# A change to a kernel

A Trainium2 kernel in Tile for eight cores. Each change is traced through the code before it is run; then its result is given, and at the end why.

## The reference

~~~python
import jax, jax.numpy as jnp
from jax import lax
import numpy as np
D_MODEL = 2048
BATCH = 1
SEQ = 256
DEPTH = 1
CHUNK = 64
GLA_HEADS = 4
GLA_V = D_MODEL // 2
GLA_DV = GLA_V // GLA_HEADS
GLA_DK = GLA_DV // 2
GLA_QK = GLA_HEADS * GLA_DK
GLA_LOWRANK = 16
GLA_TAU = 16.0
CONV_WIDTH = D_MODEL // 2
CONV_K = 3
D_FF = 11 * D_MODEL // 4
EPS = 1e-6
SPLITS = (GLA_QK, GLA_QK, GLA_V, GLA_V, GLA_LOWRANK,
          CONV_WIDTH, CONV_WIDTH, CONV_WIDTH, D_MODEL, D_MODEL)
N_IN = sum(SPLITS)
kernel_name = "hybrid_gla_shortconv_convffn_adaln"
def rmsnorm(x, g):
    xf = x.astype(jnp.float32)
    y = xf * lax.rsqrt(jnp.mean(xf * xf, axis=-1, keepdims=True) + EPS)
    return (y * g.astype(jnp.float32)).astype(x.dtype)
def causal_dwconv(x, w):
    k = w.shape[0]
    s = x.shape[1]
    xp = jnp.pad(x, ((0, 0), (k - 1, 0), (0, 0)))
    y = w[0] * xp[:, 0:s]
    for i in range(1, k):
        y = y + w[i] * xp[:, i:i + s]
    return y
def gla_chunked(q, k, v, log_a):
    b, s, h, dk = q.shape
    dv = v.shape[-1]
    nc = s // CHUNK
    def to_chunks(t):
        return t.reshape(b, nc, CHUNK, h, t.shape[-1]).transpose(1, 0, 3, 2, 4)
    def step(state, inp):
        q_c, k_c, v_c, a_c = inp
        cum = jnp.cumsum(a_c, axis=2)
        cum_end = cum[:, :, -1:, :]
        k_dec = k_c * jnp.exp(cum_end - cum)
        state = (jnp.exp(cum_end[:, :, 0, :])[..., None] * state
                 + jnp.einsum('bhld,bhle->bhde', k_dec, v_c))
        o_c = jnp.einsum('bhld,bhde->bhle', q_c, state)
        return state, o_c
    s0 = jnp.zeros((b, h, dk, dv), jnp.float32)
    _, o = lax.scan(step, s0, (to_chunks(q), to_chunks(k), to_chunks(v), to_chunks(log_a)))
    return o.transpose(1, 0, 3, 2, 4).reshape(b, s, h, dv)
def token_mixer(h, w_in, w_a2, b_a2, gla_norm_g, w_out_gla, conv_mix_w, w_out_conv, w_o):
    bsz, s, _ = h.shape
    split_idx = [int(i) for i in np.cumsum(SPLITS)[:-1]]
    q, k, v, r, lr, cb, cc, cx, ga, gb = jnp.split(h @ w_in, split_idx, axis=-1)
    log_a = jax.nn.log_sigmoid((lr @ w_a2 + b_a2).astype(jnp.float32)) / GLA_TAU
    heads = lambda t, d: t.astype(jnp.float32).reshape(bsz, s, GLA_HEADS, d)
    o = gla_chunked(heads(q, GLA_DK) * (GLA_DK ** -0.5), heads(k, GLA_DK),
                    heads(v, GLA_DV), heads(log_a, GLA_DK))
    o = rmsnorm(o, gla_norm_g).astype(h.dtype).reshape(bsz, s, GLA_V)
    y_a = (o * jax.nn.silu(r)) @ w_out_gla
    y_b = (cb * causal_dwconv(cc * cx, conv_mix_w)) @ w_out_conv
    m = jax.nn.sigmoid(ga) * y_a + jax.nn.sigmoid(gb) * y_b
    return m @ w_o
def channel_mixer(h, w_up, ffn_conv_w, w_down):
    gate, up = jnp.split(h @ w_up, 2, axis=-1)
    return (jax.nn.gelu(causal_dwconv(gate, ffn_conv_w)) * up) @ w_down
def setup_float32(seed: int = 0) -> dict:
    key = jax.random.key(0)
    ks = jax.random.split(key, 16)
    nrm = lambda k, shape, scale: jax.random.normal(k, shape, jnp.float32) * scale
    return {
        "x": nrm(ks[0], (BATCH, SEQ, D_MODEL), 1.0),
        "c": nrm(ks[1], (BATCH, D_MODEL), 1.0),
        "w_ada": nrm(ks[2], (DEPTH, D_MODEL, 6 * D_MODEL), 0.5 * D_MODEL ** -0.5),
        "b_ada": nrm(ks[3], (DEPTH, 6 * D_MODEL), 0.01),
        "norm_g": 1.0 + nrm(ks[4], (DEPTH, 4, D_MODEL), 0.05),
        "w_in": nrm(ks[5], (DEPTH, D_MODEL, N_IN), D_MODEL ** -0.5),
        "w_a2": nrm(ks[6], (DEPTH, GLA_LOWRANK, GLA_QK), GLA_LOWRANK ** -0.5),
        "b_a2": nrm(ks[7], (DEPTH, GLA_QK), 0.1),
        "gla_norm_g": 1.0 + nrm(ks[8], (DEPTH, GLA_DV), 0.05),
        "w_out_gla": nrm(ks[9], (DEPTH, GLA_V, D_MODEL), GLA_V ** -0.5),
        "conv_mix_w": nrm(ks[10], (DEPTH, CONV_K, CONV_WIDTH), 0.5),
        "w_out_conv": nrm(ks[11], (DEPTH, CONV_WIDTH, D_MODEL), CONV_WIDTH ** -0.5),
        "w_o": nrm(ks[12], (DEPTH, D_MODEL, D_MODEL), D_MODEL ** -0.5),
        "w_up": nrm(ks[13], (DEPTH, D_MODEL, 2 * D_FF), D_MODEL ** -0.5),
        "ffn_conv_w": nrm(ks[14], (DEPTH, CONV_K, D_FF), 0.5),
        "w_down": nrm(ks[15], (DEPTH, D_FF, D_MODEL), D_FF ** -0.5),
    }
def reference_float32(x, c, w_ada, b_ada, norm_g, w_in, w_a2, b_a2, gla_norm_g, w_out_gla,
              conv_mix_w, w_out_conv, w_o, w_up, ffn_conv_w, w_down):
    for l in range(DEPTH):
        mod = jax.nn.silu(c) @ w_ada[l] + b_ada[l]
        sh1, sc1, g1, sh2, sc2, g2 = [t[:, None, :] for t in jnp.split(mod, 6, axis=-1)]
        h = rmsnorm(x, norm_g[l, 0]) * (1.0 + sc1) + sh1
        y = token_mixer(h, w_in[l], w_a2[l], b_a2[l], gla_norm_g[l], w_out_gla[l],
                        conv_mix_w[l], w_out_conv[l], w_o[l])
        x = x + g1 * rmsnorm(y, norm_g[l, 1])
        h = rmsnorm(x, norm_g[l, 2]) * (1.0 + sc2) + sh2
        y = channel_mixer(h, w_up[l], ffn_conv_w[l], w_down[l])
        x = x + g2 * rmsnorm(y, norm_g[l, 3])
    return x
_drawn_inputs = setup_float32
def setup_float32(seed=0):
    import zlib
    import numpy as np
    out = dict(_drawn_inputs(seed))
    spreads = {}
    factors = {'b_ada': 3.39, 'b_a2': 7.13, 'gla_norm_g': 7.474}
    for name, (base, spread) in spreads.items():
        noise = np.random.default_rng([zlib.crc32(name.encode()), seed]).standard_normal(out[name].shape)
        drawn = base * np.exp(spread * noise) if base else spread * noise
        out[name] = __import__('jax').numpy.asarray(drawn.astype(out[name].dtype))
    for name, factor in factors.items():
        out[name] = (out[name] * factor).astype(out[name].dtype)
    return out
def setup_inputs():
    return {k: jnp.asarray(v).astype(jnp.bfloat16) for k, v in setup_float32(0).items()}
def reference(**inputs):
    out = reference_float32(**{k: v.astype(jnp.float32) for k, v in inputs.items()})
    return jax.tree.map(lambda v: v.astype(jnp.bfloat16), out)
~~~

## The kernel

This version passes the check below. Parts that the changes do not touch are left out, as marked.

~~~python
import numpy as np
import ml_dtypes
from concourse import bass, mybir
from concourse.expressions import smax
AF = mybir.ActivationFunctionType
OP = mybir.AluOpType
BF = mybir.dt.bfloat16
F32 = mybir.dt.float32
ET = mybir.EngineType
EIGHT = ("core_a", "core_b", "hbm")
G = [list(range(8))]
EPS = 1e-6
QS = 128.0 ** -0.25
# ... lines 14 to 29 left out
def kernel(tc, ins, outs):
    nc = tc.nc
    out = outs[0]
    V, A, P, T, SP = nc.vector, nc.scalar, nc.gpsimd, nc.tensor, nc.sync
# ... lines 34 to 40 left out
    pid = SP.partition_id()
    t4 = smax(pid - 4, 0)
    j4 = pid % 4
    c4 = pid // 4
# ... lines 45 to 49 left out
    def load(o, i, depth=4, after=None):
        d = SP.dma_start(out=o, in_=i)
        if len(loads) >= depth:
            tc.add_manual_dep(d.ins, loads[-depth].ins.name, DEP, reason="in flight")
        if after is not None:
            tc.add_manual_dep(d.ins, after.ins.name, DEP, reason="yield to an exchange")
        loads.append(d)
        return d
    wada = ins["w_ada"][0].rearrange("(t p) n -> p t n", p=128)
    win = ins["w_in"][0].rearrange("(t p) n -> p t n", p=128)
# ... lines 60 to 65 left out
    H = (0, 1)
# ... lines 67 to 72 left out
    ):
        cst = sb.tile([128, 393], BF, name="cst")
# ... lines 75 to 77 left out
        msk = sb.tile([128, 2], F32, name="msk")
        wa2 = sb.tile([17, 128], BF, name="wa2")
        ones = sb.tile([128, 128], BF, name="ones")
        epsT = sb.tile([128, 1], F32, name="epsT")
        ident = cst[:, 0:128]
# ... lines 83 to 85 left out
        A.dma_start(out=Q[:], in_=ins["c"][0].rearrange("(r p) -> r p", p=128))
        A.dma_start(out=cst[:], in_=cst_d[:])
        A.preload_act_table_set("natural_log_exp_and_others")
        bada = ins["b_ada"][0].rearrange("(j n) -> j n", j=6)
        P.dma_start(out=P6[3:9, 0:256], in_=bada[:, bass.ds(pp * 256, 256)])
        P.dma_start(out=P6[13:17, 0:256], in_=ins["norm_g"][0][:, bass.ds(pp * 256, 256)])
        P.dma_start(out=P6[9:12, 0:256], in_=ins["conv_mix_w"][0][:, bass.ds(tp_ * 256, 256)])
        P.dma_start(out=P6[12:13, 0:256], in_=ins["gla_norm_g"][:, :])
        P.dma_start(out=P6[0:3, :], in_=ins["ffn_conv_w"][0])
        P.dma_start(out=msk[:], in_=msk_d[bass.ds(pp, 1)].rearrange("a p m -> (a p) m"))
        P.dma_start(out=wa2[0:16, :], in_=ins["w_a2"][0][:, bass.ds(jp * 128, 128)])
        P.dma_start(out=wa2[16:17, :], in_=ins["b_a2"][:, bass.ds(jp * 128, 128)])
        P.dma_start(out=btt[:], in_=btt_d[:])
        xt = [sb.tile([128, 2048], BF, name=f"xt{h}", tag=f"xt{h}") for h in H]
        ada1 = sb.tile([128, 16, 2, 256], BF, name="ada1", tag="ada")
        wlr = sb.tile([128, 16, 16], BF, name="wlr")
# ... lines 102 to 104 left out
        wz2, wz3, wz1, wga, wgb = wza[:, :, 0], wza[:, :, 1], wzb[:, :, 0], wzb[:, :, 1], wzc
        wout = sb.tile([128, 2, 8, 256], BF, name="wout", tag="wout")
        wob = sb.tile([128, 2, 2048], BF, name="wob", tag="wob")
        xsb = sb.tile([128, 2, 256], BF, name="xsb")
        for h in H:
            for q in range(2):
                load(xt[h][64 * q : 64 * q + 64, :], x[128 * h + 64 * q : 128 * h + 64 * q + 64, :])
        for k in range(0, 16, 4):
            for j in range(2):
# ... lines 114 to 130 stand in the diff
        def params():
            pt = acc.tile([128, 6, 18], BF, name="pt", tag="acc")
            for b in range(6):
                w = 128 if b < 5 else 64
                T.transpose(pt[0:w, b, 0:17], P6[:, 128 * b : 128 * b + w], ident[0:17, 0:17])
# ... lines 136 to 142 stand in the diff
        mg3 = sb.tile([128, 256], F32, name="mg3")
        og_all = [sb.tile([128, 8, 2, 128], BF, name=f"oga{h}", tag=f"oga{h}") for h in H]
        ypt = [sb.tile([128, 2048], BF, name=f"ypt{h}") for h in H]
        yr = [sb.tile([128, 2048], BF, name=f"yr{h}", tag=f"yr{h}") for h in H]
        h2g = [sb.tile([128, 8, 2, 128], BF, name=f"h2g{h}") for h in H]
        ypt2 = ypt
        def ag(c, sem, dst, src, pat="R p f -> S p R f", **kw):
            inc = c.remote_dma_broadcast_einops(dst, src, remote_sem=sem, repeat=pat, **kw)
            c.wait_inc(sem, inc, acquire=[dst])
        def a2a(c, sem, dst, src):
            inc = c.remote_dma_broadcast_einops(dst, src, remote_sem=sem, rearrange="R (S t) f -> S (R t) f")
            c.wait_inc(sem, inc, acquire=[dst])
        def warm(n):
            wj = gsp.tile([128, 128], F32, name="wj", tag="gs")
            for _ in range(n):
                T.matmul(wj[:], ident, ident, start=True, stop=True)
        def fold(src, name):
            yp = acc.tile([128, 256], F32, name=f"yp{name}", tag="acc")
            for b in range(8):
                T.matmul(yp[:], cst[:, 265 - b : 393 - b], src[:, 256 * b : 256 * b + 256], start=b == 0, stop=b == 7)
            return yp
        hT = sb.tile([128, 16, 256], BF, name="hT", tag="hT")
        def xstat(h):
# ... lines 166 to 169 left out
            V.scalar_tensor_tensor(junk[:, 1, :], xt[h][:, 1024:2048], 1.0, xt[h][:, 1024:2048], OP.mult, OP.mult, accum_out=rx[:, 1:2])
            V.tensor_tensor(r[:], rx[:, 0:1], rx[:, 1:2], OP.add)
            A.activation(r[:], r[:], AF.Ln, scale=1.0 / 2048, bias=epsT[:])
            A.activation(r[:], r[:], AF.Exp, scale=-0.5)
            return r
        def xscale(h, r):
            V.tensor_scalar(xt[h][:], xt[h][:], r[:], None, OP.mult)
        def xpose(h, q):
            tp = acc.tile([128, 4, 128], F32, name="tp", tag="acc")
            for b in range(4):
                c = 512 * q + 128 * b
                T.matmul(tp[:, b, :], xt[h][:, c : c + 128], ident, start=True, stop=True)
# ... lines 182 to 204 stand in the diff
            shared_outs=[mg1[:]],
            sems=1,
        ) as cc:
            sems = list(cc.sems)
            def matvec(dst, wt):
                for m in range(2):
                    for k in range(16):
                        T.matmul(dst[:, m : m + 1], wt[:, k, 128 * m : 128 * m + 128], sc[:, k], start=k == 0, stop=k == 15)
            mo1 = sb.tile([128, 2, 2], F32, name="mo1")
            bc1 = sb.tile([128, 2], F32, name="bc1")
            V.tensor_scalar(bc1[:], pT[:, 0:2, 4], 1.0, None, OP.add)
            for m in range(2):
                mo1d = V.tensor_scalar(mo1[:, 1, m : m + 1], mp[1][m][:], bc1[:, m : m + 1], pT[:, m, 13:14], OP.add, OP.mult)
                A.activation(mo1[:, 0, m : m + 1], mp[0][m][:], AF.Identity, bias=pT[:, m, 3:4])
            ag(cc, sems[0], mg1[:], mo1[:].rearrange("p j m -> p (j m)"))
            xpose(1, 2)
            xpose(1, 3)
            warm(14)
        with tc.collective(
            replica_groups=G,
            shared_outs=[mg2[:], mgb[:], og_all[0][:], og_all[1][:], yr[0][:], yr[1][:], h2g[0][:], h2g[1][:]],
# ... lines 226 to 254 stand in the diff
                    A.activation(hT[:, k, :], hT[:, k, :], AF.Identity, scale=a_s, bias=b_s)
                else:
                    (P if k % 8 == 7 else V).tensor_scalar(hT[:, k, :], hT[:, k, :], a_s, b_s, OP.mult, OP.add)
            def proj(dst, wt, c0):
                for k in range(16):
                    T.matmul(dst, wt[:, k, c0 : c0 + 128], hT[:, k, :], start=k == 0, stop=k == 15)
            def proj2(wt, name):
                zp = acc.tile([128, 2, 256], F32, name=name, tag="acc")
                for m in range(2):
                    proj(zp[:, m, :], wt, 128 * m)
                return zp
            z1 = sb.tile([128, 2, 256], BF, name="z1")
            z2 = sb.tile([128, 2, 256], BF, name="z2")
            ece = sb.tile([128, 4], F32, name="ece")
            kd = sb.tile([128, 2, 128], BF, name="kd")
            vt = sb.tile([128, 2, 2, 128], BF, name="vt")
            st = sb.tile([128, 4, 256], F32, name="st", tag="st")
            stb = sb.tile([128, 4, 256], BF, name="stb")
            u = sb.tile([128, 2, 258], BF, name="u")
            V.memset(u[:, :, 0:2], 0.0)
            sr = sb.tile([128, 2, 256], BF, name="sr")
            cv = sb.tile([128, 2, 256], F32, name="cv")
# ... lines 277 to 359 stand in the diff
                sp_ = gsp.tile([128, 256], F32, name="sp_", tag="gs")
                T.matmul(sp_[:], kd[p, h, :], vt[p, h].rearrange("p m d -> p (m d)"), start=True, stop=True)
                if q == 0:
                    V.tensor_copy(st[:, q, :], sp_[:])
# ... lines 364 to 376 stand in the diff
                    T.matmul(ssp[:], ones[:], sq[:, m, :], start=m == 0, stop=m == 1)
                A.activation(ro[:, 0, :], ssp[:], AF.Ln, scale=1.0 / 256, bias=epsT[:])
                A.activation(ro[:], ro[:], AF.Exp, scale=-0.5)
                for h in H:
                    hc = hcs[h]
# ... lines 382 to 406 stand in the diff
                for i in range(2):
                    yab = acc.tile([128, 2, 128], F32, name="yab", tag="acc")
                    for m in range(2):
                        for k in range(8):
                            T.matmul(yab[:, m, :], wout[:, i, k, 128 * m : 128 * m + 128], og_all[h][:, 4 * i + k // 2, k % 2, :], start=k == 0, stop=k == 7)
                    V.tensor_tensor(sg[:, i, :, hc], sg[:, i, :, hc], yab[:], OP.mult)
                V.tensor_tensor(mT[h][:], sg[:, 0, :, hc], sg[:, 1, :, hc], OP.add)
            def mixb(h, hooks={}):
                for n in range(4):
                    wp = acc.tile([128, 512], F32, name="wp", tag="acc")
                    for k in range(2):
                        T.matmul(wp[:], mT[h][:, k, :], wob[:, k, 512 * n : 512 * n + 512], start=k == 0, stop=k == 1)
                    if n % 2:
                        V.tensor_copy(ypt[h][:, 512 * n : 512 * n + 512], wp[:])
                    else:
                        A.copy(ypt[h][:, 512 * n : 512 * n + 512], wp[:])
                    if n in hooks:
                        hooks[n]()
                a2a(cc, sems[4 + h], yr[h][:], ypt[h][:])
            x1 = [sb.tile([128, 256], F32, name=f"x1{h}") for h in H]
            def mida(h):
                yp = fold(yr[h], f"y{h}")
# ... lines 429 to 437 stand in the diff
                T.matmul(sp[:], btt[:], ss[:], start=True, stop=True)
# ... lines 439 to 448 stand in the diff
                A.activation(junk[:], x1[h][:], AF.Square, accum_out=ss[:])
                S["x", h] = ss
            def midt(h):
                S["r2", h] = rs2(S["x", h], f"x{h}")
            def midc(h):
                h2 = sb.tile([128, 256], BF, name=f"h2{h}")
                V.tensor_scalar(h2[:], x1[h][:], S["r2", h][:], None, OP.mult)
                tp = trp.tile([128, 2, 128], F32, name="h2p", tag="tr")
                for m in range(2):
                    T.matmul(tp[:, m, :], h2[:, 128 * m : 128 * m + 128], ident, start=True, stop=True)
                h2t = sb.tile([128, 2, 128], BF, name=f"h2t{h}")
                V.tensor_copy(h2t[:].rearrange("p m (b t) -> p m b t", b=8), tp[:].rearrange("p m (t b) -> p m b t", b=8))
                S["h2t", h] = h2t
            def rows(src, n, name):
                hi = sb.tile([128, n, 16], BF, name=f"hi{name}")
                lo = sb.tile([128, n, 16], BF, name=f"lo{name}")
                bc = src.to_broadcast([128, n, 16])
                V.tensor_copy(hi[:], bc)
                V.tensor_tensor(lo[:], bc, hi[:], OP.subtract)
                def go():
                    rp = gsp.tile([16, n, 128], F32, name=f"rp{name}", tag="gs")
                    for i in range(n):
                        T.matmul(rp[:, i, :], hi[:, i, :], ident, start=True, stop=False)
                        T.matmul(rp[:, i, :], lo[:, i, :], ident, start=False, stop=True)
# ... lines 473 to 477 left out
            wug = sb.tile([128, 16, 448], BF, name="wug", tag="zb")
            wuu = sb.tile([128, 16, 448], BF, name="wuu", tag="zc")
            for g in range(2):
                for k in range(0, 16, 4):
                    load(wu0[:, k : k + 4, g, :], wup[:, k : k + 4, bass.ds(pid * 704 + 5632 * g, 256)], depth=3)
            for g, t in enumerate((wug, wuu)):
                for k in range(0, 16, 2):
# ... lines 485 to 512 stand in the diff
            ada3 = sb.tile([128, 16, 256], BF, name="ada3", tag="wout")
            for k in range(0, 16, 4):
                load(ada3[:, k : k + 4, :], wada[:, k : k + 4, bass.ds(pid * 256 + 5 * 2048, 256)], depth=4)
            wda = sb.tile([128, 6, 1024], BF, name="wda", tag="ada")
            wdc = sb.tile([128, 6, 512], BF, name="wdc", tag="adab")
            wdd = sb.tile([128, 6, 512], BF, name="wdd", tag="wob")
            wdload(0, wda, 0)
            wdload(1, wda, 512)
            wdload(2, wdc, 0)
            wdload(3, wdd, 0)
            wd = [wda[:, :, 0:512], wda[:, :, 512:1024], wdc[:], wdd[:]]
            midc(0)
            ag(cc, sems[7], h2g[0][:], S["h2t", 0][:], "R p m f -> S p R m f")
            warm(8)
            gs = sb.tile([128, 6, 258], BF, name="gs")
            V.memset(gs[:, :, 0:2], 0.0)
            aT = [sb.tile([128, 6, 128], BF, name=f"aT{h}") for h in H]
            fw = pT
            h2mt = sb.tile([128, 16, 256], BF, name="h2m", tag="hT")
            h2m = [h2mt[:, :, 128 * h : 128 * h + 128] for h in H]
            def modulate(h):
                for k in range(16):
                    src = h2g[h][:, :, k % 2, 16 * (k // 2) : 16 * (k // 2) + 16]
                    a_s, b_s = mgb[:, k // 2, 2 + k % 2 : 3 + k % 2], mgb[:, k // 2, k % 2 : k % 2 + 1]
                    dst = h2m[h][:, k, :].rearrange("p (r t) -> p r t", r=8)
                    if k % 8 in (1, 4, 6):
                        A.activation(dst, src, AF.Identity, scale=a_s, bias=b_s)
                    else:
                        (P if k % 8 == 7 else V).tensor_scalar(dst, src, a_s, b_s, OP.mult, OP.add)
            def up(dst, wt, col, h):
                for k in range(16):
                    T.matmul(dst, wt[:, k, col : col + 128], h2m[h][:, k, :], start=k == 0, stop=k == 15)
            def upf(f, h):
                gu = acc.tile([128, 2, 128], F32, name="gu", tag="acc")
                w = 128
                if f < 2:
                    up(gu[:, 0, :], wu0[:, :, 0], 128 * f, h)
                    up(gu[:, 1, :], wu0[:, :, 1], 128 * f, h)
# ... lines 551 to 555 left out
                else:
                    w = 64
                    up(gu[:, 0, :], wt[:].rearrange("p k g f -> p k (g f)"), 0, h)
                    ug = gu[64:128, 0, :]
                A.copy(gs[0:w, f, 2 + 128 * h : 130 + 128 * h], gu[0:w, 0, :])
                cf = sb.tile([128, 128], F32, name="cf", tag="cf", bufs=3)
                A.activation(cf[0:w], gu[0:w, 0, :], AF.Copy, scale=fw[0:w, f, 2:3])
                o = 128 * h
                V.scalar_tensor_tensor(cf[0:w], gs[0:w, f, o + 1 : o + 129], fw[0:w, f, 1:2], cf[0:w], OP.mult, OP.add)
# ... lines 565 to 577 left out
            def fina(h):
                yp = fold(yr2[h], f"z{h}")
                S["z", h] = yp
                junk = sb.tile([128, 256], BF, name="junk2", tag="junk2")
                ss = sb.tile([128, 1], F32, name=f"ssz{h}")
                A.activation(junk[:], yp[:], AF.Square, accum_out=ss[:])
                t2 = sb.tile([128, 256], F32, name=f"t2{h}", tag=f"t1{h}")
                V.tensor_tensor(t2[:], yp[:], mg3[:], OP.mult)
                S["fin", h] = ss, t2
            def finb(h):
                ss, t2 = S["fin", h]
                r = sb.tile([128, 1], F32, name=f"rz{h}")
                sp = gsp.tile([128, 1], F32, name=f"spz{h}", tag="gs")
                T.matmul(sp[:], btt[:], ss[:], start=True, stop=True)
                A.activation(r[:], sp[:], AF.Ln, scale=1.0 / 2048, bias=epsT[:])
                A.activation(r[:], r[:], AF.Exp, scale=-0.5)
                of = sb.tile([128, 256], BF, name=f"of{h}")
                V.scalar_tensor_tensor(of[:], t2[:], r[:], x1[h][:], OP.mult, OP.add)
                S["of", h] = of
            def finc(h):
# ... lines 598 to 608 stand in the diff
            modulate(0)
            upf(0, 0)
            upf(1, 0)
            modulate(1)
            wt = sb.tile([128, 16, 2, 64], BF, name="wt")
            P.tensor_copy(wt[:, :, 0, :], wug[:, :, 384:448])
            P.tensor_copy(wt[:, :, 1, :], wuu[:, :, 384:448])
            for h in H:
                P.memset(aT[h][64:128, 5, :], 0.0)
            for t in (wda, wdc, wdd):
                P.memset(t[64:128, 5, :], 0.0)
# ... lines 620 to 623 left out
        ofg = [sb.tile([128, 2048], BF, name=f"ofg{h}", tag=f"oga{h}") for h in H]
        yr2 = [sb.tile([128, 2048], BF, name=f"yrb{h}", tag=f"xt{h}") for h in H]
        with tc.collective(
            replica_groups=G,
            shared_outs=[mg3[:], yr2[0][:], yr2[1][:], ofg[0][:], ofg[1][:]],
            sems=5,
        ) as cc:
            sems = list(cc.sems)
# ... lines 632 to 640 left out
            ag(cc, sems[0], mg3[:], moc[:].rearrange("t n f -> t (n f)"), "R t f -> S (t R) f")
# ... lines 642 to 646 left out
            a2a(cc, sems[1], yr2[0][:], ypt2[0][:])
# ... lines 648 to 657 left out
            a2a(cc, sems[2], yr2[1][:], ypt2[1][:])
# ... lines 659 to 662 left out
~~~

## The check

Each version is built for the chip and then run in the instruction-level simulator with its race detector on. The run must end, and the outputs must be finite and agree with the reference within bounds. A version can fail by a data race, a semaphore race, a deadlock, NaN or inf, wrong values, a read of memory that it has not written, or a refusal by the build. The simulator fills memory that was never written with NaN and refuses most reads of bytes that still belong to an earlier tile. Tile gives a tile its slot at its first write; tiles of one tag take their slots in the order in which the code first writes them, while other ready work may be reordered; a deadlock over slots is found when the kernel is built. The race detector takes semaphore waits and drains, with what follows from them, as order. Queue order serves between TensorE's matmuls and transposes, except in the row-tile case below; on another engine it does not order a compute instruction's write after an earlier compute instruction's read, whatever the distance. It also counts as data races, when nothing orders them, two engines on one PSUM bank and 32-partition quadrant, reads included; two matmuls from different row tiles of one tiling mode into one bank and quadrant; and two Pool instructions in which different Q7 cores both read or both write the same 16 partitions, the cores being counted from each operand's start partition. A wait on an engine's compute instruction covers its earlier compute instructions. Most reads of SBUF or PSUM bytes last written under another tensor's name are refused, padding included.

## Change 1, to the kernel above

~~~diff
--- before.py
+++ after.py
@@ -114,17 +114,19 @@
                 load(ada1[:, k : k + 4, j, :], wada[:, k : k + 4, bass.ds(pid * 256 + j * 2048, 256)])
         def winload(t, off, after=None):
             for k in range(0, 16, 4):
-                load(t[:, k : k + 4, :], win[:, k : k + 4, bass.ds(off, 256)], after=after if k > 8 else None)
+                load(t[:, k : k + 4, :], win[:, k : k + 4, bass.ds(off, 256)])
         qt = trp.tile([128, 16], BF, name="qt", tag="tr")
         T.transpose(qt[:], Q[:], ident[0:16, 0:16])
         cT = sb.tile([128, 16], F32, name="cT")
-        V.tensor_copy(cT[:], qt[:])
         ec = sb.tile([128, 16], F32, name="ec")
-        A.activation(ec[:], cT[:], AF.Exp, scale=-1.0)
-        V.tensor_scalar(ec[:], ec[:], 1.0, None, OP.add)
-        V.reciprocal(ec[:], ec[:])
         sc = sb.tile([128, 16, 1], BF, name="sc")
-        V.tensor_tensor(sc[:, :, 0], cT[:], ec[:], OP.mult)
+        dg = sb.tile([128, 2, 3, 128], BF, name="dg")
+        def silu_c():
+            V.tensor_copy(cT[:], qt[:])
+            A.activation(ec[:], cT[:], AF.Exp, scale=-1.0)
+            V.tensor_scalar(ec[:], ec[:], 1.0, None, OP.add)
+            V.reciprocal(ec[:], ec[:])
+            V.tensor_tensor(sc[:, :, 0], cT[:], ec[:], OP.mult)
         pT = sb.tile([128, 6, 17], F32, name="pT")
         gm = sb.tile([128, 2], F32, name="gm")
         cw = sb.tile([128, 2, 3], F32, name="cw")
@@ -136,7 +138,7 @@
             V.tensor_copy(pT[:, 0:5, :], pt[:, 0:5, 0:17])
             V.tensor_copy(pT[0:64, 5, :], pt[0:64, 5, 0:17])
             V.tensor_scalar(gm[:], pT[:, 0:2, 12], msk[:, 0:1], None, OP.mult)
-            V.tensor_scalar(cw[:], pT[:, 0:2, 9:12], msk[:, 1:2], 1.0 / QS, OP.mult, OP.mult)
+            V.tensor_scalar(cw[:], pT[:, 0:2, 9:12], msk[:, 1:2], None, OP.mult)
         mg1 = sb.tile([128, 8, 4], F32, name="mg1")
         mg2 = sb.tile([128, 256], F32, name="mg2")
         mgb = sb.tile([128, 8, 4], F32, name="mgb")
@@ -182,23 +184,25 @@
             eng = A.copy if q % 2 else V.tensor_copy
             eng(hT[:, 4 * q : 4 * q + 4, 128 * h : 128 * h + 128], tp[:])
         r0 = xstat(0)
+        silu_c()
         r1 = xstat(1)
         xscale(0, r0)
         xscale(1, r1)
-        for q in range(4):
-            xpose(0, q)
-        params()
         mp = [[(gsp, trp)[j].tile([128, 1], F32, name="mp1", tag=("gs", "tr")[j]) for m in range(2)] for j in range(2)]
         def mv1(g):
             for k in range(4 * g, 4 * g + 4):
                 for j in range(2):
                     for m in range(2):
-                        T.matmul(mp[j][m][:], ada1[:, k, j, 128 * m : 128 * m + 128], sc[:, k], start=k == 0, stop=k == 15)
+                        mm = T.matmul(mp[j][m][:], ada1[:, k, j, 128 * m : 128 * m + 128], sc[:, k], start=k == 0, stop=k == 15)
+            return mm
         mv1(0)
+        for q in range(4):
+            xpose(0, q)
+        mv1(1)
+        params()
         xpose(1, 0)
+        mv2d = mv1(2)
         xpose(1, 1)
-        mv1(1)
-        mv1(2)
         mv1(3)
         with tc.collective(
             replica_groups=G,
@@ -226,29 +230,30 @@
             sems=8,
         ) as cc:
             sems = [None] + list(cc.sems)
-            winload(wz2, j4 * 256 + c4 * (4112 - 1024) + 1024, after=mo1d)
+            for c in (1, 0):
+                for k in (0, 8):
+                    off = j4 * 128 + (t4 * 128 + c4 * 3088 if c == 0 else c4 * (3088 + 128 - 512) + 512)
+                    if c == 0 and k == 0:
+                        load(wlr[:], win[:, :, 3072:3088], after=mv2d)
+                    load(wz1[:, k : k + 8, 128 * c : 128 * c + 128], win[:, k : k + 8, bass.ds(off, 128)])
+            winload(wz2, j4 * 256 + c4 * (4112 - 1024) + 1024)
             winload(wz3, j4 * 256 + c4 * (5136 - 2048) + 2048)
-            load(wlr[:], win[:, :, 3072:3088])
-            for k in (0, 8):
-                load(wz1[:, k : k + 8, 0:128], win[:, k : k + 8, bass.ds(j4 * 128 + t4 * 128 + c4 * 3088, 128)])
-            for k in (0, 8):
-                load(wz1[:, k : k + 8, 128:256], win[:, k : k + 8, bass.ds(j4 * 128 + t4 * 128 + c4 * (3088 + 128 - 512) + 512, 128)])
             winload(wga, pid * 256 + 6160)
             winload(wgb, pid * 256 + 8208)
             for i, w in enumerate((wog, woc)):
                 for k in (0, 4):
                     load(wout[:, i, k : k + 4, :], w[:, k : k + 4, :])
-            for k in range(2):
-                for n in range(2):
+            for n in range(2):
+                for k in range(2):
                     load(wob[:, k, 1024 * n : 1024 * n + 1024], wo[:, k, 1024 * n : 1024 * n + 1024])
-            for h in H:
-                load(xsb[:, h, :], x[bass.ds(pid * 16 + h * 128, 16), :].rearrange("t (b f) -> (t b) f", b=8))
             ada2 = sb.tile([128, 16, 2, 256], BF, name="ada2", tag="ada")
             ada2b = sb.tile([128, 16, 256], BF, name="ada2b", tag="adab")
             ad2 = [ada2[:, :, 0], ada2[:, :, 1], ada2b]
             for j in range(3):
                 for k in range(0, 16, 4):
                     load(ad2[j][:, k : k + 4, :], wada[:, k : k + 4, bass.ds(pid * 256 + (j + 2) * 2048, 256)])
+                for h in H if j == 0 else ():
+                    load(xsb[:, h, :], x[bass.ds(pid * 16 + h * 128, 16), :].rearrange("t (b f) -> (t b) f", b=8))
             for k in range(16):
                 a_s, b_s = mg1[:, k // 2, 2 + k % 2 : 3 + k % 2], mg1[:, k // 2, k % 2 : k % 2 + 1]
                 if k % 8 in (1, 4, 6):
@@ -277,83 +282,77 @@
             sg = sb.tile([128, 2, 2, 256], F32, name="sg")
             lrT = sb.tile([17, 256], BF, name="lrT")
             V.memset(lrT[:], 1.0)
+            for m in range(2):
+                for d in range(3):
+                    V.tensor_scalar(dg[:, m, d, :], ident, cw[:, m, d : d + 1], None, OP.mult)
             S = {}
             def sigmoid(t):
                 A.activation(t, t, AF.Ln, bias=1.0)
                 A.activation(t, t, AF.Exp, scale=-1.0)
-            zp = proj2(wz2, "z2p")
-            A.copy(z2[:], zp[:])
-            z3p = acc.tile([128, 2, 256], F32, name="z3p", tag="acc")
-            proj(z3p[:, 0, :], wz3, 0)
-            vtp = trp.tile([128, 2, 2, 128], F32, name="vtp", tag="tr")
-            for h in H:
-                for m in range(2):
-                    T.matmul(vtp[:, h, m, :], z2[:, m, 128 * h : 128 * h + 128], ident, start=True, stop=True)
-            V.tensor_copy(vt[:], vtp[:])
-            proj(z3p[:, 1, :], wz3, 128)
             er = sb.tile([128, 2, 256], F32, name="er")
-            A.activation(er[:], z3p[:], AF.Exp, scale=-1.0)
             lrs = sb.tile([128, 2, 16], BF, name="lrs")
+            la1 = sb.tile([128, 2, 128], F32, name="la1")
+            la = sb.tile([128, 2, 128], BF, name="la")
+            zn = sb.tile([128, 2, 128], F32, name="zn")
+            dec = sb.tile([128, 2, 128], BF, name="dec")
+            sq = sb.tile([128, 2, 256], BF, name="sq")
+            og = sb.tile([128, 2, 256], F32, name="og")
+            ro = sb.tile([128, 1, 256], F32, name="ro")
+            ogb = sb.tile([128, 2, 256], BF, name="ogb")
+            hcs = [slice(0, 128), slice(128, 256)]
+            def projs(dst, wt, c0, steps={}, cols=slice(0, 256)):
+                for k in range(16):
+                    T.matmul(dst, wt[:, k, c0 : c0 + 128], hT[:, k, cols], start=k == 0, stop=k == 15)
+                    for f in steps.get(k, ()):
+                        f()
+            z1p = acc.tile([128, 2, 256], F32, name="z1p", tag="acc")
+            ktp = trp.tile([128, 2, 128], F32, name="ktp", tag="tr")
+            projs(z1p[:, 1, :], wz1, 128)
+            A.activation(z1[:, 1, :], z1p[:, 1, :], AF.Copy, scale=QS)
             for h in H:
                 lrp = gsp.tile([128, 16], F32, name="lrp", tag="gs")
                 for k in range(16):
                     T.matmul(lrp[:], hT[:, k, 128 * h : 128 * h + 128], wlr[:, k, :], start=k == 0, stop=k == 15)
                 V.tensor_copy(lrs[:, h, :], lrp[:])
-            V.tensor_tensor(u[:, :, 2:258], z2[:], z3p[:], OP.mult)
-            def conv(m):
-                V.tensor_scalar(cv[:, m, :], u[:, m, 2:258], cw[:, m, 2:3], None, OP.mult)
-                V.scalar_tensor_tensor(cv[:, m, :], u[:, m, 1:257], cw[:, m, 1:2], cv[:, m, :], OP.mult, OP.add)
-                V.scalar_tensor_tensor(cv[:, m, :], u[:, m, 0:256], cw[:, m, 0:1], cv[:, m, :], OP.mult, OP.add)
-            def srm(m):
-                V.scalar_tensor_tensor(sr[:, m, :], z3p[:, m, :], gm[:, m : m + 1], er[:, m, :], OP.mult, OP.mult)
-            z1p = acc.tile([128, 2, 256], F32, name="z1p", tag="acc")
-            lp = gsp.tile([16, 2, 128], F32, name="lp", tag="gs")
-            zz = gsp.tile([128, 2, 128], F32, name="zz", tag="gs")
-            sf = gsp.tile([128, 260], F32, name="sf", tag="gs")
-            la1 = sb.tile([128, 2, 128], F32, name="la1")
-            la = sb.tile([128, 2, 128], BF, name="la")
-            zn = sb.tile([128, 2, 128], F32, name="zn")
-            for k in range(16):
-                T.matmul(z1p[:, 0, :], wz1[:, k, 0:128], hT[:, k, :], start=k == 0, stop=k == 15)
-                if k == 4:
-                    for h in H:
-                        T.matmul(lp[:, h, :], lrs[:, h, :], ident, start=True, stop=True)
-                    V.tensor_copy(lrT[0:16, :], lp[:].rearrange("p h t -> p (h t)"))
-                if k == 10:
-                    for h in H:
-                        T.matmul(zz[:, h, :], lrT[:, 128 * h : 128 * h + 128], wa2[:], start=True, stop=True)
-            V.tensor_scalar(zn[:], zz[:], 0.0, None, OP.min)
-            V.scalar_tensor_tensor(la1[:], zn[:], 2.0, zz[:], OP.mult, OP.subtract)
-            A.activation(la1[:], la1[:], AF.Exp)
-            A.activation(la1[:], la1[:], AF.Ln, bias=1.0)
-            sigmoid(er[:])
-            conv(0)
-            V.tensor_tensor(la[:], zn[:], la1[:], OP.subtract)
-            conv(1)
-            for k in range(16):
-                T.matmul(z1p[:, 1, :], wz1[:, k, 128:256], hT[:, k, :], start=k == 0, stop=k == 15)
-                if k == 12:
-                    T.matmul(sf[:, 0:256], cst[:, 128:256], la[:].rearrange("p h d -> p (h d)"), start=True, stop=True)
-                    for h in H:
-                        T.matmul(sf[:, 256 + 2 * h : 258 + 2 * h], la[:, h, :], cst[:, 256:258], start=True, stop=True)
-            dec = sb.tile([128, 2, 128], BF, name="dec")
-            A.activation(dec[:], sf[:, 0:256].rearrange("p (h d) -> p h d", h=2), AF.Exp)
-            A.activation(ece[:], sf[:, 256:260], AF.Exp)
-            V.tensor_scalar(z1[:, 1, :], z1p[:, 1, :], QS, None, OP.mult)
-            A.activation(z1[:, 0, :], z1p[:, 0, :], AF.Copy, scale=QS)
-            gpa = acc.tile([128, 2, 256], F32, name="gpa", tag="acc")
-            gpb = acc.tile([128, 2, 256], F32, name="gpb", tag="acc")
-            op = acc.tile([128, 2, 256], F32, name="op", tag="acc")
-            ktp = trp.tile([128, 2, 128], F32, name="ktp", tag="tr")
-            sq = sb.tile([128, 2, 256], BF, name="sq")
-            og = sb.tile([128, 2, 256], F32, name="og")
-            ro = sb.tile([128, 1, 256], F32, name="ro")
-            ogb = sb.tile([128, 2, 256], BF, name="ogb")
-            hcs = [slice(0, 128), slice(128, 256)]
-            def s_kt():
+            def s_lp():
+                lp = gsp.tile([16, 2, 128], F32, name="lp", tag="gs")
+                for h in H:
+                    T.matmul(lp[:, h, :], lrs[:, h, :], ident, start=True, stop=True)
+                V.tensor_copy(lrT[0:16, :], lp[:].rearrange("p h t -> p (h t)"))
+            def s_zz():
+                zz = gsp.tile([128, 2, 128], F32, name="zz", tag="gs")
+                for h in H:
+                    T.matmul(zz[:, h, :], lrT[:, 128 * h : 128 * h + 128], wa2[:], start=True, stop=True)
+                V.tensor_scalar(zn[:], zz[:], 0.0, None, OP.min)
+                V.scalar_tensor_tensor(la1[:], zn[:], 2.0, zz[:], OP.mult, OP.subtract)
+                A.activation(la1[:], la1[:], AF.Exp)
+                A.activation(la1[:], la1[:], AF.Ln, bias=1.0)
+                V.tensor_tensor(la[:], zn[:], la1[:], OP.subtract)
+            def s_ktp():
                 for h in H:
                     T.matmul(ktp[:, h, :], z1[:, 1, 128 * h : 128 * h + 128], ident, start=True, stop=True)
+            def s_sf():
+                sf = gsp.tile([128, 260], F32, name="sf", tag="gs")
+                T.matmul(sf[:, 0:256], cst[:, 128:256], la[:].rearrange("p h d -> p (h d)"), start=True, stop=True)
+                for h in H:
+                    T.matmul(sf[:, 256 + 2 * h : 258 + 2 * h], la[:, h, :], cst[:, 256:258], start=True, stop=True)
+                A.activation(dec[:], sf[:, 0:256].rearrange("p (h d) -> p h d", h=2), AF.Exp)
+                A.activation(ece[:], sf[:, 256:260], AF.Exp)
                 V.tensor_tensor(kd[:], ktp[:], dec[:], OP.mult)
+            projs(z1p[:, 0, :], wz1, 0, {5: [s_lp], 11: [s_zz], 13: [s_ktp]})
+            A.activation(z1[:, 0, :], z1p[:, 0, :], AF.Copy, scale=QS)
+            z2p = acc.tile([128, 2, 256], F32, name="z2p", tag="acc")
+            projs(z2p[:, 0, :], wz2, 0)
+            A.copy(z2[:, 0, :], z2p[:, 0, :])
+            projs(z2p[:, 1, :], wz2, 128, {3: [s_sf]})
+            A.copy(z2[:, 1, :], z2p[:, 1, :])
+            vtp = trp.tile([128, 2, 2, 128], F32, name="vtp", tag="tr")
+            def s_vt():
+                for h in H:
+                    for m in range(2):
+                        T.matmul(vtp[:, h, m, :], z2[:, m, 128 * h : 128 * h + 128], ident, start=True, stop=True)
+                V.tensor_copy(vt[:, 0], vtp[:, 0])
+                A.copy(vt[:, 1], vtp[:, 1])
             def s_state(q):
                 h, c = q // 2, q % 2
                 p = slice(64 * c, 64 * c + 64)
@@ -364,13 +363,27 @@
                 else:
                     V.scalar_tensor_tensor(st[:, q, :], st[:, q - 1, :], ece[:, q : q + 1], sp_[:], OP.mult, OP.add)
                 A.copy(stb[:, q, :], st[:, q, :])
+            z3p = acc.tile([128, 2, 256], F32, name="z3p", tag="acc")
+            op = acc.tile([128, 2, 256], F32, name="op", tag="acc")
             def s_op(q):
                 for m in range(2):
                     T.matmul(op[:, m, 64 * q : 64 * q + 64], stb[:, q, 128 * m : 128 * m + 128], z1[:, 0, 64 * q : 64 * q + 64], start=True, stop=True)
+            projs(z3p[:, 0, :], wz3, 0, {5: [s_vt], 13: [lambda: s_state(0), lambda: s_state(1)]})
+            projs(z3p[:, 1, :], wz3, 128, {3: [lambda: s_state(2)], 6: [lambda: s_state(3)], 9: [lambda: s_op(0), lambda: s_op(1)]})
+            V.tensor_tensor(u[:, :, 2:258], z2[:], z3p[:], OP.mult)
+            A.activation(er[:], z3p[:], AF.Exp, scale=-1.0)
+            sigmoid(er[:])
+            for m in range(2):
+                V.scalar_tensor_tensor(sr[:, m, :], z3p[:, m, :], gm[:, m : m + 1], er[:, m, :], OP.mult, OP.mult)
+            def s_conv():
+                cvp = trp.tile([128, 2, 256], F32, name="cvp", tag="tr")
+                for m in range(2):
+                    for d in range(3):
+                        T.matmul(cvp[:, m, :], dg[:, m, d, :], u[:, m, d : d + 256], start=d == 0, stop=d == 2)
+                V.scalar_tensor_tensor(cv[:], cvp[:], 1.0 / QS, z1[:], OP.mult, OP.mult)
             def s_sq():
                 A.activation(sq[:], op[:], AF.Square)
                 V.tensor_tensor(og[:], op[:], sr[:], OP.mult)
-                V.tensor_tensor(cv[:], cv[:], z1[:], OP.mult)
             def s_ss():
                 ssp = gsp.tile([128, 256], F32, name="ssp", tag="gs")
                 for m in range(2):
@@ -382,25 +395,19 @@
                     V.tensor_tensor(og[:, :, hc], og[:, :, hc], ro[:, :, hc].to_broadcast([128, 2, 128]), OP.mult)
                     V.tensor_tensor(ogb[:, :, hc], og[:, :, hc], cv[:, :, hc], OP.add)
                     ag(cc, sems[1 + h], og_all[h][:], ogb[:, :, hc], "R p b t -> S p R b t")
-            steps = {
-                (0, 0, 3): [s_kt],
-                (0, 0, 8): [lambda: s_state(0), lambda: s_state(1)],
-                (0, 0, 15): [lambda: s_state(2)],
-                (0, 1, 2): [lambda: s_state(3), lambda: srm(0), lambda: srm(1)],
-                (0, 1, 5): [lambda: s_op(0), lambda: s_op(1)],
-                (0, 1, 10): [lambda: s_op(2), lambda: s_op(3), s_sq],
-                (1, 0, 3): [s_ss],
-            }
-            for g, (gp, wg) in enumerate(((gpa, wga), (gpb, wgb))):
-                for m in range(2):
-                    for k in range(16):
-                        T.matmul(gp[:, m, :], wg[:, k, 128 * m : 128 * m + 128], hT[:, k, :], start=k == 0, stop=k == 15)
-                        for f in steps.get((g, m, k), ()):
-                            f()
+            gpa = acc.tile([128, 2, 256], F32, name="gpa", tag="acc")
+            gpb = acc.tile([128, 2, 256], F32, name="gpb", tag="acc")
+            projs(gpa[:, 0, :], wga, 0, {0: [lambda: s_op(2), lambda: s_op(3), s_sq], 9: [s_conv], 12: [s_ss]})
+            projs(gpa[:, 1, :], wga, 128)
             A.activation(sg[:, 0], gpa[:], AF.Exp, scale=-1.0)
             sigmoid(sg[:, 0])
-            A.activation(sg[:, 1], gpb[:], AF.Exp, scale=-1.0)
-            sigmoid(sg[:, 1])
+            def gate_b(h):
+                A.activation(sg[:, 1, :, hcs[h]], gpb[:, :, hcs[h]], AF.Exp, scale=-1.0)
+                sigmoid(sg[:, 1, :, hcs[h]])
+            for m in range(2):
+                projs(gpb[:, m, 0:128], wgb, 128 * m, cols=hcs[0])
+            gate_b(0)
+            projs(gpb[:, 0, 128:256], wgb, 0, cols=hcs[1])
             mT = [sb.tile([128, 2, 128], BF, name=f"mT{h}") for h in H]
             def mixa(h):
                 hc = hcs[h]
@@ -429,9 +436,7 @@
                 junk = sb.tile([128, 256], BF, name="junk2", tag="junk2")
                 ss = sb.tile([128, 1], F32, name=f"ssy{h}")
                 A.activation(junk[:], yp[:], AF.Square, accum_out=ss[:])
-                t1 = sb.tile([128, 256], F32, name=f"t1{h}", tag=f"t1{h}")
-                V.tensor_tensor(t1[:], yp[:], mg2[:], OP.mult)
-                S["m", h] = ss, t1
+                S["m", h] = ss, yp
             def rs2(ss, name):
                 r = sb.tile([128, 1], F32, name=f"r{name}")
                 sp = gsp.tile([128, 1], F32, name=f"sp{name}", tag="gs")
@@ -439,10 +444,11 @@
                 A.activation(r[:], sp[:], AF.Ln, scale=1.0 / 2048, bias=epsT[:])
                 A.activation(r[:], r[:], AF.Exp, scale=-0.5)
                 return r
+            def midq(h):
+                S["r", h] = rs2(S["m", h][0], f"y{h}")
             def midr(h):
-                ss, t1 = S["m", h]
-                r = rs2(ss, f"y{h}")
-                V.scalar_tensor_tensor(x1[h][:], t1[:], r[:], xsb[:, h, :], OP.mult, OP.add)
+                V.scalar_tensor_tensor(x1[h][:], S["m", h][1][:], S["r", h][:], mg2[:], OP.mult, OP.mult)
+                V.tensor_tensor(x1[h][:], x1[h][:], xsb[:, h, :], OP.add)
             def mids(h):
                 junk = sb.tile([128, 256], BF, name="junk2", tag="junk2")
                 ss = sb.tile([128, 1], F32, name=f"ssx{h}")
@@ -485,28 +491,38 @@
                     load(t[:, k : k + 2, :], wup[:, k : k + 2, bass.ds(pid * 704 + 5632 * g + 256, 448)], depth=3 + g)
             mpa = gsp.tile([128, 2], F32, name="mpa", tag="gs")
             m2a = sb.tile([128, 2, 1], F32, name="m2a")
-            warm(18)
             mixa(0)
+            projs(gpb[:, 1, 128:256], wgb, 128, cols=hcs[1])
+            gate_b(1)
+            mixb(0)
+            mixa(1)
+            warm(8)
+            mixb(1)
+            warm(4)
+            mida(0)
+            warm(4)
+            midq(0)
             matvec(mpa, ad2[0])
             V.tensor_tensor(m2a[:, :, 0], mpa[:], pT[:, 0:2, 5], OP.add)
             V.tensor_tensor(m2a[:, :, 0], m2a[:, :, 0], pT[:, 0:2, 14], OP.mult)
             ra = rows(m2a[:], 2, "a")
-            mixb(0)
+            warm(4)
             moa = ra()
             ag(cc, sems[3], mg2[:], moa[:].rearrange("t n f -> t (n f)"), "R t f -> S (t R) f")
-            mixa(1)
+            mida(1)
+            warm(4)
+            midq(1)
+            midr(0)
+            mids(0)
             mpb = gsp.tile([128, 2, 2], F32, name="mpb", tag="gs")
             matvec(mpb[:, 0], ad2[1])
-            warm(4)
-            mida(0)
-            mixb(1, {1: lambda: midr(0), 3: lambda: mids(0)})
+            midt(0)
             matvec(mpb[:, 1], ad2[2])
             m2b = sb.tile([128, 2, 2], F32, name="m2b")
             V.tensor_tensor(m2b[:, 0, :], mpb[:, 0, :], pT[:, 0:2, 6], OP.add)
             V.scalar_tensor_tensor(m2b[:, 1, :], pT[:, 0:2, 7], 1.0, mpb[:, 1, :], OP.add, OP.add)
             V.tensor_tensor(m2b[:, 1, :], m2b[:, 1, :], pT[:, 0:2, 15], OP.mult)
             ag(cc, sems[6], mgb[:], m2b[:].rearrange("p j m -> p (j m)"))
-            midt(0)
             def wdload(n, t, c):
                 load(t[:, 0:5, c : c + 512], wdn[0:640, 512 * n : 512 * n + 512].rearrange("(t p) n -> p t n", p=128), depth=4)
                 load(t[0:64, 5, c : c + 512], wdn[640:704, 512 * n : 512 * n + 512], depth=4)
@@ -598,11 +614,8 @@
                 ag(cc, sems[3 + h], ofg[h][:], S["of", h][:], "R (t b) f -> S (R t) (b f)", sizes={"b": 8})
                 for q in range(2):
                     SP.dma_start(out=out[0, 128 * h : 128 * h + 128, 1024 * q : 1024 * q + 1024], in_=ofg[h][:, 1024 * q : 1024 * q + 1024])
-            mida(1)
-            warm(10)
             midr(1)
             mids(1)
-            warm(10)
             midt(1)
             midc(1)
             ag(cc, sems[8], h2g[1][:], S["h2t", 1][:], "R p m f -> S p R m f")
~~~

### Trace

1. Hunks in order.
 a. `winload` ignores `after`. The silu chain moves into `silu_c()`; `dg` [128,2,3,128] bf16 is new (1536 B per partition).
 b. `cw` loses its `1.0 / QS`.
 c. `mv1`, `xpose`, `params` are reordered; `mv2d` is the last matmul of `mv1(2)`; `silu_c()` follows `xstat(0)`.
 d. Loads: `wlr`, `wz1` come first, `wob` loops swap, `xsb` goes behind `ada2`'s first third.
 e. Mixer projections go z1, z2, z3, ga, gb; the convolution becomes matmuls into `cvp` (tag "tr"); `s_lp`..`s_sf` become steps.
 f. `gpb` is computed in column halves, with `gate_b`.
 g. `mida` keeps `yp` in PSUM instead of `t1`; `midr` is two V ops; `midq` is split off.
 h. Order of mixa, mixb, mida, and the sems[3] exchange changes; the last half of `gpb` is projected after `mixa(0)`.
 i. `mida(1)` leaves the tail.

2. Start-up. `T.transpose(qt[:], ...)` takes a "tr" slot; `V.tensor_copy(cT[:], qt[:])` now comes after `xstat(0)`'s V work, which uses only `xt`, `junk` and small tiles. `mv1(0)` first-writes two "gs" tiles and two "tr" tiles. If "tr" has two slots, the second needs `qt` released; that copy precedes it and needs nothing from `mv1`. `sc` also comes from that chain before any `mv1` matmul. `xpose` and `params` use tag "acc", so the four live `mp` tiles block nothing until `mo1`'s reads, and `warm(14)` comes after those. Each `mp` accumulates in its own tile, hence its own bank, so no `start` clears another open group's bits.

3. Does `load(wlr[:], ..., after=mv2d)` hold SP in a cycle? `mv1(2)` reads `ada1` for k = 8..11 and `sc`. `ada1`'s loads precede it on SP; `params`, ahead on TensorE, needs the Pool loads of `P6`. Nothing before `mv2d` needs a load behind `wlr`. No cycle. `mm` is bound by the loop before `return mm`.

4. Offsets. For c == 0: `j4 * 128 + (t4 * 128 + c4 * 3088)`; pid 0 gives 0, pid 5 gives 128+128+3088, as before. For c == 1: `j4*128 + c4*(3088+128-512) + 512`, as before. Both halves of `wz1` get k = 0..7 and 8..15. `for h in H if j == 0 else ()` parses as a conditional iterable, so `xsb` is loaded for both h, once.

5. The new convolution. `dg[:, m, d, :]` is `ident` times `cw[:, m, d]`, written by V after `params` wrote `cw`. Dropping `1.0 / QS` leaves a weight that came through bf16 times `msk`, so a 0/1 mask would make the bf16 diagonal exact; `msk`'s contents are in left-out lines. The matmul gives diag · `u[:, m, d : d + 256]`: d = 0 with tap 0, d = 2 with tap 2, which matches the removed `u[:, m, 2:258]` × `cw[..., 2:3]`. `u[:, :, 0:2]` is memset and the rest is written from `z2` × `z3p` before `s_conv`. Then `cvp * (1.0 / QS) * z1` equals the old product. One PSUM input, fp32 output in SBUF: legal. The group for m = 1 starts after m = 0 has finished; the Trainium skill's PSUM page says a first matmul clears bits, not data, so m = 0 survives.

6. Mixer banks. `z1p` is one 2 KiB bank: m = 1 first, then A reads it into `z1[:, 1]`, then m = 0 writes. Could A read while TensorE writes that bank? Tile serialises same-bank accesses of two engines, so k = 0 waits for A. `s_ktp` at k = 13 then finds `z1[:, 1]` ready, with no mutual wait. The same holds for `z2p`'s copies. No step reads `z1p`, `z3p` or `gpa` inside its own open group. `vtp` is read by V and A; the bank rule orders them too.

7. Steps by hand. k = 5 `s_lp` needs `lrs`, copied earlier. k = 11 `s_zz` needs `lrT`, whose row 16 is memset to one. `s_sf` in z2 m = 1 at k = 3 needs `la`. z3 m = 0 k = 5 `s_vt`, k = 13 states 0, 1; m = 1 states 2, 3, `s_op(0)`, `s_op(1)`; ga k = 0 `s_op(2)`, `s_op(3)`, `s_sq`; k = 9 `s_conv`; k = 12 `s_ss`. Every reader follows its writer; `sr` precedes `s_sq`, `cv` precedes `ogb`. `sp_` for q = 0 and q = 1 comes from rows 0–63 and 64–127, but two live tiles never share a bank, and slot reuse waits for V's read, so no row-tile pair meets in a bank unordered.

8. Slots of "acc". First writes: z1p, z2p, z3p, op, gpa, gpb, yab. With three slots: op takes z1p's, gpa z2p's, gpb z3p's (released by u, er, sr), yab op's. The pool size is in left-out lines, but no tile waits on one that waits on it.

9. `gpb` halves. Columns 0:128 for both m, `gate_b(0)` reads them, then `projs(gpb[:, 0, 128:256]...)` starts. Its `start` clears bits only; the finished first half was already read. `mixa(0)` reads `sg[:, 1, :, 0:128]` only, written by `gate_b(0)`. `gate_b(1)` precedes `mixa(1)`.

10. Suspicion: `wuu` has tag "zc" and its loads stand in the code before the last read of `wgb`, which is `wzc`, apparently of that tag (its declaration is left out). Does that deadlock? The `wuu` load must wait for the release, hence for `projs(gpb[:, 1, 128:256], wgb, ...)`. That matmul needs `wgb` (loaded earlier on SP), `hT`, and TensorE's turn after `mixa(0)`, which needs `wout` (loaded earlier) and `og_all[0]`, sent before. None needs `wuu` or an SP load behind it. A release depends on all accessors, so the load is late, not circular; `ada3`, `wda` and `wdd` follow `mixa(1)`, `matvec(mpb[:, 1], ad2[2])` and `mixb(1)` in the code.

11. Exchanges. Order is sems 4, 5, 3, 6, 7, 8 on every core. `mida(0)` needs all cores' `mixb(0)`, sent ahead of it everywhere; `midr(0)` needs `mg2`, sent before it. Each semaphore keeps one sender set and one wait. No core waits for something a peer sends only after that same wait.

12. `yp` lifetime. `yp0` and `yp1` hold two banks until `midr(0)` and `midr(1)`; between `mida(1)` and `midr(1)` the printed code opens no "acc" tile, and `gu` comes with `upf` afterwards. `midr`: `yp * r * mg2`, then plus `xsb`, equals the old form; one PSUM input. "gs": `mpb` lives across `midt(0)`'s `sp`, two tiles, and the tag must hold two already for `mp[0]`.

13. SBUF grows by 1536 B for `dg`; tag `t1{h}` remains for `t2`. The total cannot be formed.

14. Weighing. No fault was followed to a failure. The riskiest new access is the late read of `wgb` past the `wuu` loads, closed by the release covering all accessors and by nothing before `projs(gpb[:, 1, 128:256], wgb, 128, cols=hcs[1])` needing those loads. The left-out pool sizes and the space leave some doubt. The forecast is a pass.

Verdict before the run: it passes the check (chance of passing: 84 in 100).

### Result

The version gave wrong values.

~~~text
AssertionError: relative error 5.992876e-02 > 2e-2
assert 0.05992876029225916 < 0.02
~~~

## Trying a fix

The message gives only a relative error, 5.992876e-02 against 2e-2; no line is named. Before the change both halves of `wz1` had `t4 * 128` in their offset. The change put that term inside the `c == 0` arm of `off`, so the second half lost it; step 4 of the trace wrongly calls it unchanged. `t4` is 0 up to pid 4, then 1, 2, 3. Cores 5, 6, 7 load the second half from 3344, 3472, 3600 instead of 3472, 3728, 3984. `z1[:, 1, :]` then gates `cvp[:, 1]` with other channels of `cb`: 384 of 1024 convolution channels are wrong. A repair must give both arms `t4 * 128`; moving it outside the conditional in `off` serves both loads of each half. The offsets of `wz2`, `wz3`, `wga`, `wgb` kept their values.

~~~diff
--- before.py
+++ after.py
@@ -233,5 +233,5 @@
             for c in (1, 0):
                 for k in (0, 8):
-                    off = j4 * 128 + (t4 * 128 + c4 * 3088 if c == 0 else c4 * (3088 + 128 - 512) + 512)
+                    off = j4 * 128 + t4 * 128 + (c4 * 3088 if c == 0 else c4 * (3088 + 128 - 512) + 512)
                     if c == 0 and k == 0:
                         load(wlr[:], win[:, :, 3072:3088], after=mv2d)
~~~

Both offsets again equal the earlier kernel's on every core. The largest, on core 7, is 3984, and its 128 columns end at 4112, where `cc` begins. The patch adds no tile, load, wait or exchange, and the build and the run already got as far as the comparison. What remains is a second numerical slip hidden by the first; the tap order, the `1.0 / QS` factor and the split `midr` recount correctly, so a pass is likely. Chance of passing: 95 in 100.

The patched version passed the check.

The run confirms that restoring `t4 * 128` to the `c == 1` arm brings the outputs within bounds; the patched version was not run on a chip. The patch cures the fault and gives up nothing of the change: the merged loop, the early `wz1` loads and `after=mv2d` all stay. It does not test the new convolution or the split `midr` one by one. The code shows no other place to mend.

## Why change 1 failed

The deciding rule is Python's own grammar: inside brackets, a conditional expression takes the whole sum before `if` as its first arm and the whole sum after `else` as its second, so a term meant for both must stand outside the conditional expression or be written in each arm. Before the change each half of `wz1` had its own load with its full offset. The wrong columns still lie inside the `cb` block, so nothing is out of bounds or non-finite. A chip would load the same wrong columns, so it would be harmed too.

The trace in hindsight. Step 4 went wrong. It wrote the `c == 1` offset as `j4*128 + c4*(3088+128-512) + 512` and closed with "as before", without setting it beside the removed line, which still had `+ t4 * 128`. Numbers were run only for pid 0 and pid 5 on the `c == 0` arm. Pid 5 on the other arm gives 128 + 2704 + 512 = 3344, the very value of 128 + 128 + 3088 computed for `c == 0`; two halves of one weight tile with the same columns would have shown the fault.

Step 14 then named the late `wgb` read as the riskiest access and overlooked this one. Step 11 speaks of one wait per semaphore, but `cc.wait_inc` executes nothing by default: this core's later accesses of the acquired buffers wait. Its list also omits the exchanges on sems 1 and 2. Step 1h calls the part of `gpb` projected after `mixa(0)` its last half; `gpb[:, 1, 128:256]` is a quarter of it. None of these slips bears on the failure.

To carry over. When separate loads are merged into one loop with a conditional offset, expand each arm and compare it term by term with the line it replaces, using a core index for which every term is non-zero (here pid 5 to 7).
